# Reworked head and tail of the decoder-step kernel: earlier row replication for the first expert group, a split final gather, and a four-quadrant layout for the last 32 prompt rows

A Trainium2 kernel in raw Bass, reviewed for correctness before it was run.

## The reference

~~~python
import math
import jax, jax.numpy as jnp
from jax import lax
import numpy as np
D_MODEL = 1024
BATCH = 1
SEQ = 256
DEPTH = 2
DEC_BATCH = 8
DEC_SEQ = 4
PAST_LEN = 2048
PAGE_SIZE = 128
CHUNK = 128
A_GROUPS = 8
A_GROUP_DIM = 128
D_A = A_GROUPS * A_GROUP_DIM
D_B = D_MODEL
CONV_W = 31
N_MEM = 256
M_HEADS = 4
M_HEAD_DIM = 256
D_M = M_HEADS * M_HEAD_DIM
PEER_HEADS = 8
PEER_KEY_DIM = 128
PEER_HALF = PEER_KEY_DIM // 2
N_KEYS = 128
N_EXPERTS = N_KEYS * N_KEYS
PEER_TOPK = 16
PEER_BLOCK = 256
EPS = 1e-6
SPLITS = [D_A, 2 * D_A, 2 * D_A + D_B, 2 * D_A + 2 * D_B, 2 * D_A + 2 * D_B + D_M,
          2 * D_A + 2 * D_B + D_M + D_MODEL, 2 * D_A + 2 * D_B + D_M + 2 * D_MODEL]
D_IN = 2 * D_A + 2 * D_B + D_M + 3 * D_MODEL
kernel_name = 'hybrid_sgu_conformer_peer_decoder_step'
def _rmsnorm(x, g):
    xf = x.astype(jnp.float32)
    y = xf * lax.rsqrt(jnp.mean(xf * xf, axis=-1, keepdims=True) + EPS)
    return (y * g.astype(jnp.float32)).astype(x.dtype)
def _layernorm(x, g, b):
    xf = x.astype(jnp.float32)
    mu = jnp.mean(xf, axis=-1, keepdims=True)
    var = jnp.mean(jnp.square(xf - mu), axis=-1, keepdims=True)
    y = (xf - mu) * lax.rsqrt(var + EPS)
    return (y * g.astype(jnp.float32) + b.astype(jnp.float32)).astype(x.dtype)
def _spatial_gate(u, v, ws, bs, ln_g, ln_b):
    n, t, _ = u.shape
    L = min(t, CHUNK)
    nc = t // L
    vn = _layernorm(v, ln_g, ln_b)
    vc = vn.reshape(n, nc, L, A_GROUPS, A_GROUP_DIM)
    w = jnp.tril(ws[:, :L, :L])
    s = jnp.einsum('gts,ncsgd->nctgd', w, vc) + bs[:, :L].T[None, None, :, :, None]
    return u * s.reshape(n, t, D_A), vn
def _causal_depthwise(x_ext, w, b):
    y = lax.conv_general_dilated(x_ext, w[:, None, :], (1,), 'VALID',
                                 dimension_numbers=('NWC', 'WIO', 'NWC'),
                                 feature_group_count=x_ext.shape[-1])
    return y + b
def _mem_attend(q, mk, mv):
    n, t, _ = q.shape
    qh = q.reshape(n, t, M_HEADS, M_HEAD_DIM)
    s = jnp.einsum('nthd,nmhd->nhtm', qh, mk).astype(jnp.float32) * (M_HEAD_DIM ** -0.5)
    p = jax.nn.softmax(s, axis=-1).astype(q.dtype)
    o = jnp.einsum('nhtm,nmhd->nthd', p, mv)
    return o.reshape(n, t, D_M)
def _mixing_sublayer(x, mem_k, mem_v, conv_past, w):
    xn = _rmsnorm(x, w['norm_mix_g'])
    h = xn @ w['w_in']
    u_a, v_a, val_b, gate_b, q_m, gl_a, gl_b, gl_m = jnp.split(h, SPLITS, axis=-1)
    y_a, vn = _spatial_gate(jax.nn.gelu(u_a, approximate=False), jax.nn.gelu(v_a, approximate=False),
                            w['a_ws'], w['a_bs'], w['a_ln_g'], w['a_ln_b'])
    glu = val_b * jax.nn.sigmoid(gate_b)
    ext = jnp.concatenate([conv_past, glu], axis=1)
    new_conv = ext[:, -(CONV_W - 1):]
    c = _causal_depthwise(ext, w['b_conv_w'], w['b_conv_b'])
    y_b = jax.nn.silu(_layernorm(c, w['b_ln_g'], w['b_ln_b']))
    y_m = _mem_attend(q_m, mem_k, mem_v)
    merged = (jax.nn.sigmoid(gl_a) * (y_a @ w['w_o_a'])
              + jax.nn.sigmoid(gl_b) * (y_b @ w['w_o_b'])
              + jax.nn.sigmoid(gl_m) * (y_m @ w['w_o_m']))
    return x + merged @ w['w_out'], vn, new_conv
def _peer(xn, wq, keys, u_tab, v_tab):
    n, t, d = xn.shape
    n_tok = n * t
    n_blk = -(-n_tok // PEER_BLOCK)
    pad = n_blk * PEER_BLOCK - n_tok
    xt = jnp.pad(xn.reshape(n_tok, d), ((0, pad), (0, 0))).reshape(n_blk, PEER_BLOCK, d)
    def block(xb):
        q = (xb @ wq).reshape(PEER_BLOCK, PEER_HEADS, 2, PEER_HALF)
        s = jnp.einsum('bhpk,hpnk->bhpn', q, keys)
        v1, i1 = lax.top_k(s[:, :, 0], PEER_TOPK)
        v2, i2 = lax.top_k(s[:, :, 1], PEER_TOPK)
        cand = (v1[..., :, None] + v2[..., None, :]).reshape(PEER_BLOCK, PEER_HEADS, PEER_TOPK * PEER_TOPK)
        cv, ci = lax.top_k(cand, PEER_TOPK)
        e1 = jnp.take_along_axis(i1, ci // PEER_TOPK, axis=-1)
        e2 = jnp.take_along_axis(i2, ci % PEER_TOPK, axis=-1)
        eid = e1 * N_KEYS + e2
        g = jax.nn.softmax(cv.astype(jnp.float32), axis=-1).astype(xb.dtype)
        hid = jax.nn.gelu(jnp.einsum('bd,bhkd->bhk', xb, u_tab[eid]), approximate=False)
        return jnp.einsum('bhk,bhkd->bd', g * hid, v_tab[eid])
    y = lax.map(block, xt)
    return y.reshape(n_blk * PEER_BLOCK, d)[:n_tok].reshape(n, t, d)
def setup_inputs(seed: int = 0) -> dict:
    key = jax.random.key(seed)
    ks = iter(jax.random.split(key, 40))
    f32 = jnp.float32
    def nrm(shape, scale):
        return jax.random.normal(next(ks), shape, f32) * scale
    def gain(shape):
        return 1.0 + 0.05 * jax.random.normal(next(ks), shape, f32)
    return {
        'x_prompt': nrm((BATCH, SEQ, D_MODEL), 1.0),
        'x_sample': nrm((DEC_BATCH, DEC_SEQ, D_MODEL), 1.0),
        'mem_prompt': nrm((BATCH, N_MEM, D_MODEL), 1.0),
        'cache_mem_k': nrm((DEPTH, DEC_BATCH, N_MEM, M_HEADS, M_HEAD_DIM), 1.0),
        'cache_mem_v': nrm((DEPTH, DEC_BATCH, N_MEM, M_HEADS, M_HEAD_DIM), 1.0),
        'state_conv': nrm((DEPTH, DEC_BATCH, CONV_W - 1, D_B), 0.5),
        'norm_mix_g': gain((DEPTH, D_MODEL)),
        'w_in': nrm((DEPTH, D_MODEL, D_IN), D_MODEL ** -0.5),
        'a_ln_g': gain((DEPTH, D_A)),
        'a_ln_b': nrm((DEPTH, D_A), 0.02),
        'a_ws': nrm((DEPTH, A_GROUPS, CHUNK, CHUNK), 0.5 * CHUNK ** -0.5),
        'a_bs': gain((DEPTH, A_GROUPS, CHUNK)),
        'b_conv_w': nrm((DEPTH, CONV_W, D_B), CONV_W ** -0.5),
        'b_conv_b': nrm((DEPTH, D_B), 0.02),
        'b_ln_g': gain((DEPTH, D_B)),
        'b_ln_b': nrm((DEPTH, D_B), 0.02),
        'mem_norm_g': gain((DEPTH, D_MODEL)),
        'w_mem_k': nrm((DEPTH, D_MODEL, D_M), D_MODEL ** -0.5),
        'w_mem_v': nrm((DEPTH, D_MODEL, D_M), D_MODEL ** -0.5),
        'w_o_a': nrm((DEPTH, D_A, D_MODEL), D_A ** -0.5),
        'w_o_b': nrm((DEPTH, D_B, D_MODEL), D_B ** -0.5),
        'w_o_m': nrm((DEPTH, D_M, D_MODEL), D_M ** -0.5),
        'w_out': nrm((DEPTH, D_MODEL, D_MODEL), 0.5 * D_MODEL ** -0.5),
        'norm_ffn_g': gain((DEPTH, D_MODEL)),
        'peer_wq': nrm((DEPTH, D_MODEL, PEER_HEADS * PEER_KEY_DIM), D_MODEL ** -0.5),
        'peer_keys': nrm((DEPTH, PEER_HEADS, 2, N_KEYS, PEER_HALF), PEER_HALF ** -0.5),
        'peer_u': nrm((DEPTH, N_EXPERTS, D_MODEL), D_MODEL ** -0.5),
        'peer_v': nrm((DEPTH, N_EXPERTS, D_MODEL), (PEER_HEADS * PEER_TOPK) ** -0.5),
        'final_norm_g': gain((D_MODEL,)),
    }
def reference(x_prompt, x_sample, mem_prompt, cache_mem_k, cache_mem_v, state_conv,
              norm_mix_g, w_in, a_ln_g, a_ln_b, a_ws, a_bs, b_conv_w, b_conv_b, b_ln_g, b_ln_b,
              mem_norm_g, w_mem_k, w_mem_v, w_o_a, w_o_b, w_o_m, w_out,
              norm_ffn_g, peer_wq, peer_keys, peer_u, peer_v, final_norm_g):
    xp, xs = x_prompt, x_sample
    n_p, n_mem = mem_prompt.shape[0], mem_prompt.shape[1]
    mk_p, mv_p, conv_p, conv_s, chunk_v_s = [], [], [], [], []
    for l in range(DEPTH):
        lw = {'norm_mix_g': norm_mix_g[l], 'w_in': w_in[l], 'a_ln_g': a_ln_g[l], 'a_ln_b': a_ln_b[l],
              'a_ws': a_ws[l], 'a_bs': a_bs[l], 'b_conv_w': b_conv_w[l], 'b_conv_b': b_conv_b[l],
              'b_ln_g': b_ln_g[l], 'b_ln_b': b_ln_b[l], 'w_o_a': w_o_a[l], 'w_o_b': w_o_b[l],
              'w_o_m': w_o_m[l], 'w_out': w_out[l]}
        mem_n = _rmsnorm(mem_prompt, mem_norm_g[l])
        kp = (mem_n @ w_mem_k[l]).reshape(n_p, n_mem, M_HEADS, M_HEAD_DIM)
        vp = (mem_n @ w_mem_v[l]).reshape(n_p, n_mem, M_HEADS, M_HEAD_DIM)
        zero_past = jnp.zeros((xp.shape[0], CONV_W - 1, D_B), xp.dtype)
        xp, _, cp = _mixing_sublayer(xp, kp, vp, zero_past, lw)
        xp = xp + _peer(_rmsnorm(xp, norm_ffn_g[l]), peer_wq[l], peer_keys[l], peer_u[l], peer_v[l])
        xs, vns, cs = _mixing_sublayer(xs, cache_mem_k[l], cache_mem_v[l], state_conv[l], lw)
        xs = xs + _peer(_rmsnorm(xs, norm_ffn_g[l]), peer_wq[l], peer_keys[l], peer_u[l], peer_v[l])
        mk_p.append(kp)
        mv_p.append(vp)
        conv_p.append(cp)
        conv_s.append(cs)
        chunk_v_s.append(vns)
    y_prompt = _rmsnorm(xp, final_norm_g)
    y_sample = _rmsnorm(xs, final_norm_g)
    new_mem_k_prompt = jnp.stack(mk_p)
    new_mem_v_prompt = jnp.stack(mv_p)
    new_conv_prompt = jnp.stack(conv_p)
    new_conv_sample = jnp.stack(conv_s)
    new_chunk_v_sample = jnp.stack(chunk_v_s)
    return (y_prompt, y_sample, new_mem_k_prompt, new_mem_v_prompt, new_conv_prompt, new_conv_sample, new_chunk_v_sample)
_drawn_inputs = setup_inputs
def setup_inputs(seed=0):
    import zlib
    import numpy as np
    out = dict(_drawn_inputs(seed))
    spreads = {}
    factors = {'a_ln_b': 2.787,
     'a_bs': 4.172,
     'b_conv_b': 4.812,
     'b_ln_g': 3.731,
     'b_ln_b': 8.0,
     'norm_ffn_g': 3.812}
    for name, (base, spread) in spreads.items():
        noise = np.random.default_rng([zlib.crc32(name.encode()), seed]).standard_normal(out[name].shape)
        drawn = base * np.exp(spread * noise) if base else spread * noise
        out[name] = __import__('jax').numpy.asarray(drawn.astype(out[name].dtype))
    for name, factor in factors.items():
        out[name] = (out[name] * factor).astype(out[name].dtype)
    return out
~~~

## The kernel before

This version passed the check below.

Parts that the change does not touch are left out, as marked.

~~~python
from contextlib import ExitStack
import numpy as np
import concourse.bass as bass
from concourse import mybir
F32 = mybir.dt.float32
U32 = mybir.dt.uint32
ALU = mybir.AluOpType
ACT = mybir.ActivationFunctionType
AX = mybir.AxisListType
P = 128
DEPTH = 2
D = 1024
KB = D // P
T_S = 32
NSEQ, DSEQ = 8, 4
TILES = 3
CONV_W = 31
PAST = CONV_W - 1
M = 256
HEADS, HD = 4, 256
EPS = 1e-6
PH, NK, TOPK = 8, 128, 16
NEXP = NK * NK
NEG = -3.0e38
PORTIONS = 2 * DEPTH
COLS = (P, P + T_S)
TB = ((0,), (1, 2))
GROUPS = (4, 5)
STEPS = (8, 10)
FIRST = [sum(STEPS[i % 2] for i in range(m)) for m in range(PORTIONS + 1)]
NSTEP = FIRST[PORTIONS]
PAIRS = 8
SLOTS = 5
SCORE_SLOTS = 10
GROUP = []
# ... lines 36 to 47 left out
EARLY = [(1, "glu", i) for i in range(4)]
ITEMS = [it for m in range(PORTIONS) for it in items(m) if it not in EARLY]
ITEM = {it: n for n, it in enumerate(ITEMS)}
RING = 4
WKIND = [("glu", 8), ("mk", 4), ("mv", 4), ("q", 4), ("va", 4), ("ua", 4), ("mg", 24), ("mw", 24), ("out", 4), ("wq", 4)]
GATE, OWN = (0, 4, 8, 10, 16, 18), (2, 6, 12, 14, 20, 22)
WROW = {}
# ... lines 55 to 57 left out
NW = len(WROW)
PER = dict(
# ... lines 60 to 72 left out
RUN = ("ids", "cmax", "gexp", "scaled", "dots", "gel", "diag", "v_used", "xrep", "xadd")
# ... lines 74 to 118 left out
PLACE = []
# ... lines 120 to 126 left out
LEAD, TAIL = 2, 10
DENSE = ("glu", "mk", "mv", "q", "O", "va", "ua", "sg", "mg", "gt", "pr", "mt", "out")
TURN = []
# ... lines 130 to 153 left out
def build(nc, x_in, consts_in, mem_in, cache_in, state_in, w_in, small_in, vecs_in, fing_in, ws_in, wss_in,
          keys_in, uv_in, y_out, memk_out, memv_out, convp_out, convs_out, vn_out):
    with ExitStack() as ctx:
        def sb(name, shape, dt=F32):
            return ctx.enter_context(nc.sbuf_tensor(name, shape, dt))
        def sem(name):
            return ctx.enter_context(nc.semaphore(name))
        S = {name: sem("s_" + name) for name in tuple(PER) + RUN}
        w_landed = [sem(f"w_landed{i}") for i in range(RING)]
        uv_landed = [sem(f"uv_landed{i}") for i in range(SLOTS)]
        x_landed = [sem(f"x_landed{t}") for t in range(TILES)]
        early_landed = [sem(f"early_landed{i}") for i in range(len(EARLY))]
        consts_landed, small_landed = sem("consts_landed"), sem("small_landed")
        mem_landed, state_landed, ws_landed = sem("mem_landed"), sem("state_landed"), sem("ws_landed")
        k_stored, v_stored, k_landed, v_landed = sem("k_stored"), sem("v_stored"), sem("k_landed"), sem("v_landed")
        fing_landed, y_rows = sem("fing_landed"), sem("y_rows")
        spread_landed = sem("spread_landed")
        conv_stored, vn_stored, y_stored = sem("conv_stored"), sem("vn_stored"), sem("y_stored")
        sq_y, ms_y, rt_y, one_set = sem("sq_y"), sem("ms_y"), sem("rt_y"), sem("one_set")
        uv_region = sb("uv", [P, 2 * SLOTS * 2 * D])
        uvbuf = [uv_region[:, 2 * D * i:2 * D * (i + 1)] for i in range(2 * SLOTS)]
        ring_region = sb("ring", [P, RING * 2 * D])
        ring = [ring_region[:, 2 * D * i:2 * D * (i + 1)] for i in range(RING)]
        x = sb("x", [P, TILES, D])
        consts = sb("consts", [P, 2 * P + 32 + 16])
        ident, ones = consts[:, 0:P], consts[:, P:2 * P]
        fold = consts[:, 2 * P:2 * P + 32]
        iota16 = consts[:, 2 * P + 32:2 * P + 48]
        small = sb("small", [P, KB * CONV_W + 5 * KB])
# ... lines 183 to 185 left out
        BS, LN_G, LN_B, FFN_G = (slice(32 * i, 32 * i + KB) for i in range(4))
# ... lines 187 to 203 left out
        seqz_own = ext_s_flat[:, 0:260 * NSEQ].rearrange("p (n x) -> p n x", n=NSEQ)[:, :, 0:256].rearrange(
            "p n (b c) -> p n b c", b=8)[:, :, :, 0:4]
        sg = sb("sg", [P, 2, COLS[1]])
        rb = sb("rb", [P, COLS[1]])
        turn_rows = sg[:, 0, 0:P]
        taps_s = merged_flat[:, 0:T_S * CONV_W].rearrange("p (n t w) -> p n t w", n=NSEQ, t=DSEQ)
        phase = sb("phase", [P, 4 * D])
        xrep = [sb(f"xrep{i}", [P, D]) for i in range(2)]
        xr_own = [phase[:, 0:D], phase[0:T_S, D:2 * D]]
        xr_first = [xrep[1][:, :], xrep[0][0:T_S, :]]
        kT = phase[:, 0:2 * D].rearrange("p (c t) -> p c t", c=KB)
        vmem = phase[:, 2 * D:4 * D].rearrange("p (m d) -> p m d", m=2)
        vn = [phase[:, 0:D], phase[0:T_S, D:2 * D]]
        wsT = phase[:, 2 * D:3 * D].rearrange("p (g t) -> p g t", g=KB)
        wsS = phase[0:T_S, 3 * D:3 * D + KB * T_S].rearrange("p (g t) -> p g t", g=KB)
        csq = [phase[:, 0:KB * n].rearrange("p (c t) -> p c t", c=KB) for n in COLS]
        gate_rows = [phase[:, D + 512 * i:D + 512 * (i + 1)] for i in range(2)]
        pqT = phase[:, 0:KB * COLS[1]].rearrange("p (c t) -> p c t", c=KB)
        xnf_s = phase[0:T_S, KB * COLS[1]:KB * COLS[1] + D]
# ... lines 223 to 235 left out
        gsum, grec, ncmax = cut(1), cut(1), cut(1)
        diag = sb("diag", [P, 4, 2, 32])
        gated_fold = sb("gated_fold", [P, 2 * PAIRS, 32])
        stat = sb("stat", [P, 60])
        ssq, msq, rt, rstd = (stat[:, 3 * i:3 * i + 3] for i in range(4))
        rsum, rmax, nmax, rinv = (stat[:, 12 + 2 * i:14 + 2 * i] for i in range(4))
        mv = stat[:, 20:26].rearrange("p (t c) -> p t c", t=3)
        bnst = stat[:, 26:38]
        one, root_one = stat[:, 50:51], stat[:, 51:52]
        lnv, lrt, lrs = (stat[:, 38 + 2 * i:40 + 2 * i] for i in range(3))
        idx_u = sb("idx_u", [P, 112], U32)
        ids = idx_u[:, 0:32]
        top_i = idx_u[:, 32:64]
        cand_i = idx_u[:, 64:80]
        ab_u = idx_u[:, 80:112]
        bank = [ctx.enter_context(nc.psum_tensor(f"bank{i}", [P, 512], F32)) for i in range(8)]
        vbank, turn, s_bank, t_bank = bank[0:2], bank[2:5], bank[5:7], bank[7]
        def score_bank(m, k):
            return (t_bank, turn[1] if m else vbank[1]) if k % 2 else s_bank
        block = ctx.enter_context(nc.Block())
        ROWS = (P, T_S)
# ... lines 257 to 270 left out
        def _(sp):
# ... lines 272 to 290 left out
            for m in range(PORTIONS):
# ... lines 292 to 300 left out
                for n, it in enumerate(items(m)):
# ... lines 302 to 311 left out
                    if p == 1 and n == 8:
                        sp.wait_ge(S["pe_xt"], at("pe_xt", m, 3))
                        sp.wait_ge(S["pe_sc"], at("pe_sc", m, 0))
                        sp.wait_ge(k_stored, 16 * (l + 1))
                        sp.dma_start(phase[:, 0:2 * D], memk_out[rows_l, :]).then_inc(k_landed, 16)
                    load(*it)
                    kind, i = it[1:]
# ... lines 319 to 323 left out
                    if p == 0 and (kind, i) == ("mv", 2):
                        sp.wait_ge(S["kt"], at("kt", m, 4))
                        sp.dma_start(memk_out[rows_l, :], phase[:, 0:2 * D]).then_inc(k_stored, 16)
                    if p == 0 and (kind, i) == ("va", 3):
                        sp.wait_ge(S["vm"], at("vm", m, 4))
                        sp.dma_start(memv_out[rows_l, :], phase[:, 2 * D:4 * D]).then_inc(v_stored, 16)
                    if m == 0 and (kind, i) == ("mv", 0):
                        for i, rows in enumerate((LN_G, LN_B)):
                            sp.dma_start(ln_rows[i], vecs_in[rows, :].rearrange("k c -> (k c)").unsqueeze(0).to_broadcast([P, D])).then_inc(
                                spread_landed, 16)
                        for _, _, c in EARLY:
                            r = WROW["glu", c]
                            sp.dma_start(uvbuf[6 + c], w_in[P * r:P * (r + 1), :]).then_inc(early_landed[c], 16)
                    if p == 0 and (kind, i) == ("out", 0):
                        sp.wait_ge(S["pe_sgu"], at("pe_sgu", m + 1, 0))
                        sp.dma_start(phase[:, 2 * D:4 * D], memv_out[rows_l, :]).then_inc(v_landed, 16)
                    if (kind, i) == (("mg", 2), ("ck", 5))[p]:
                        sp.wait_ge(S["pe_o"], at("pe_o", m, 4))
# ... lines 342 to 347 left out
                        sp.dma_start(vn_out[T_S * l:T_S * (l + 1), :], vn[1]).then_inc(vn_stored, 16)
            sp.wait_ge(S["pe_sc"], at("pe_sc", PORTIONS, 0))
            sp.dma_start(fing, fing_in).then_inc(fing_landed, 16)
            sp.wait_ge(y_rows, 1)
            sp.dma_start(y_out[:, 0:D], y_rows_buf[0]).then_inc(y_stored, 16)
            sp.wait_ge(y_rows, 2)
            sp.dma_start(y_out[0:T_S, 2 * D:3 * D], y_rows_buf[2]).then_inc(y_stored, 16)
            sp.wait_ge(y_rows, 3)
            sp.dma_start(y_out[0:96, D:2 * D], y_rows_buf[1][0:96]).then_inc(y_stored, 16)
            for n in range(2):
                sp.wait_ge(y_rows, 4 + n)
                sp.dma_start(y_out[96:P, D + 512 * n:D + 512 * (n + 1)], y_rows_buf[1][96:P, 512 * n:512 * (n + 1)]).then_inc(y_stored, 16)
            sp.wait_ge(k_stored, DEPTH * 16)
            sp.wait_ge(v_stored, DEPTH * 16)
            sp.wait_ge(conv_stored, DEPTH * 32)
            sp.wait_ge(vn_stored, DEPTH * 16)
            sp.wait_ge(y_stored, 16 * (TILES + 2))
        @block.gpsimd
        def _(pool):
            def gather(t):
                s, k, b = t // PAIRS, t % PAIRS, t % SLOTS
                pool.wait_ge(S["ids"], s + 1)
                if t in (3, 4):
                    pool.wait_ge(S["pe_glu"], at("pe_glu", 1, 4 * (t - 2)))
                if t >= SLOTS:
                    pool.wait_ge(S["v_used"], t - SLOTS + 1)
                for i in range(2):
                    c = 16 * (s % 2) + 2 * k + i
                    nc.gpsimd.indirect_dma_start(
                        out=uvbuf[2 * b + i], out_offset=None, in_=uv_in,
                        in_offset=bass.IndirectOffsetOnAxis(ap=ids[:, c:c + 1], axis=0),
                    ).then_inc(uv_landed[b], 16)
            def mixing(m):
                l, p = m // 2, m % 2
                place = PLACE[p]
                yield place["tr"]
                if m:
                    pool.wait_ge(S["conv"], at("conv", m, 0))
                if p == 0:
                    if m:
                        pool.wait_ge(conv_stored, 32 * l)
                    nc.gpsimd.memset(ext_p[:, :, 0:PAST], 0.0).then_inc(S["head"], 1)
                else:
                    pool.wait_ge(S["glu"], at("glu", m, 0))
                    nc.gpsimd.tensor_copy(ext_p[:, :, 0:PAST], ext_p[:, :, P:P + PAST]).then_inc(S["head"], 1)
                if p:
                    yield place["va1"]
                    pool.wait_ge(S["conv_s"], at("conv_s", m, 1))
                    pool.wait_ge(conv_stored, 32 * (l + 1))
                    nc.gpsimd.memset(ext_s_flat[:, 0:256 * NSEQ], 0.0).then_inc(S["seq_zero"], 1)
                    pool.wait_ge(S["seq_zero"], at("seq_zero", m, 1))
                    pool.wait_ge(S["q"], at("q", m, 4))
                    nc.gpsimd.tensor_copy(seqz_own, yMA[:, :, P:P + T_S].rearrange("p b (n t) -> p n b t", n=NSEQ)).then_inc(S["qz"], 1)
                yield place["mg3" if p else "pr0"]
                pool.wait_ge(ws_landed, 48 * l + (48 if p else 16))
                nc.gpsimd.affine_select(out=wsT, in_=wsT, compare_op=ALU.is_ge, fill=0.0, base=0,
                                        pattern=[[0, KB], [1, P]], channel_multiplier=-1).then_inc(S["ws_masked"], 1)
# ... lines 405 to 421 left out
        def _(act):
            def A(out, in_, func, name, bias=0.0, scale=1.0, accum=None):
                ins = nc.scalar.activation(out, in_, func, bias=bias, scale=scale, **({} if accum is None else {"accum_out": accum}))
                return ins.then_inc(S[name], 1)
            def norm_rows(m):
                if m >= 2:
                    act.wait_ge(S["pe_sc"], at("pe_sc", m, 0))
                for i, t in enumerate(TB[m % 2]):
                    r = ROWS[i]
                    act.wait_ge(x_landed[t], 16)
                    if m >= 2:
                        act.wait_ge(S["xadd"], sum(GROUPS[j % 2] for j in range(m - 1)))
                    A((xr_first if m == 1 else xr_own)[i], x[0:r, t], ACT.Square, "sq", accum=ssq[0:r, t:t + 1])
                for i, t in enumerate(TB[m % 2]):
# ... lines 436 to 438 left out
            def mixing(m):
# ... lines 440 to 444 left out
                for c in range(KB):
# ... lines 446 to 452 left out
                    if p == 0 and c == 1:
                        act.wait_ge(mem_landed, 16 * (l + 1))
                        act.wait_ge(S["pe_xt"], at("pe_xt", m, 2))
                        A(kT, memT, ACT.Square, "memsq")
                    if p == 0 and c == (4 if m == 0 else 3):
# ... lines 458 to 579 left out
                if p:
# ... lines 581 to 585 left out
                    A(yMA[:, :, P:P + T_S].rearrange("p (h d) t -> p h d t", h=HEADS),
                      t_bank[:, 0:256].rearrange("p (d h t) -> p h d t", d=2, h=HEADS), ACT.Copy, "o_s")
                def gates(first, last):
                    for c in range(first, last):
                        yield place[f"mg{c + 1 if c % 8 == 0 else c}"]
# ... lines 591 to 667 left out
                    n = FIRST[m] + k
                    act.wait_ge(S["pe_sc"], at("pe_sc", m, k + 1))
                    if n >= SCORE_SLOTS:
                        act.wait_ge(S["cmax"], n - SCORE_SLOTS + 1)
                    for b in range(2):
                        ins = nc.scalar.activation(scores[:, n % SCORE_SLOTS, NK * b:NK * (b + 1)], score_bank(m, k)[b][:, 0:NK], ACT.Copy)
                    ins.then_inc(S["score"], 1)
                for i in range(4):
                    yield place[f"wq{i}"]
                    act.wait_ge(S["pe_wq"], at("pe_wq", m, i + 1))
                    A(pqT[:, 2 * i:2 * i + 2, 0:nt], two(turn[i % 3], nt), ACT.Copy, "pq")
                    if i == 1:
                        yield from score(0)
                for k in range(1, STEPS[p]):
                    yield from score(k)
            def repeat_rows(gg, i):
                m, t, _, r0 = GROUP[gg]
                if i == 0:
                    act.wait_ge(S["xfrow"], at("xfrow", m + 1, 0))
                    if gg == 0:
                        act.wait_ge(S["pe_xt"], at("pe_xt", 1, 3))
                    if gg >= 2:
                        act.wait_ge(S["dots"], 2 * PAIRS * (gg - 1))
                ins = nc.scalar.activation(xrep[gg % 2][32 * i:32 * (i + 1), :], xnf[1 if t == 2 else 0][r0:r0 + 32], ACT.Copy)
                if i == 3:
                    ins.then_inc(S["xrep"], 1)
            def gate_exp(s):
                act.wait_ge(S["cmax"], s + 1)
                A(gexp, cand_v, ACT.Exp, "gexp", bias=ncmax, accum=gsum)
            def diags(t):
# ... lines 698 to 700 left out
                if t >= 4:
                    act.wait_ge(S["v_used"], t - 3)
                for i in range(2):
                    c = 2 * k + i
                    ins = nc.scalar.activation(diag[:, t % 4, i], gated_fold[:, c], ACT.Copy, scale=gel[:, 16 * (s % 2) + c:16 * (s % 2) + c + 1])
                ins.then_inc(S["diag"], 1)
            before = sum(GROUPS[i % 2] for i in range(PORTIONS - 1))
            def final(t, rows, groups):
                act.wait_ge(S["pe_sc"], at("pe_sc", PORTIONS, 0))
                act.wait_ge(S["xadd"], groups)
                nc.scalar.activation(y_rows_buf[t][rows], x[rows, t], ACT.Square, accum_out=ssq[rows, t:t + 1]).then_inc(sq_y, 1)
            def final_root(t, rows, j):
                act.wait_ge(ms_y, j + 1)
                nc.scalar.activation(rt[rows, t:t + 1], msq[rows, t:t + 1], ACT.Sqrt).then_inc(rt_y, 1)
            act.wait_ge(one_set, 1)
            nc.scalar.activation(root_one, one, ACT.Sqrt)
            stepper(mixing(0))(1e9)
            for i in range(4):
                repeat_rows(0, i)
            gate_exp(0)
            first = stepper(mixing(1))
            for m in range(PORTIONS):
                mix = first if m == 0 else stepper(mixing(m + 1)) if m + 1 < PORTIONS else None
                for u in range(PAIRS * STEPS[m % 2]):
                    t = PAIRS * FIRST[m] + u
                    s, k = t // PAIRS, t % PAIRS
                    act.wait_ge(S["dots"], t + 1)
                    c = 16 * (s % 2) + 2 * k
# ... lines 729 to 737 left out
                        final(0, slice(0, P), before)
                        final_root(0, slice(0, P), 0)
                    if m == PORTIONS - 1 and u == 24:
                        final(2, slice(0, T_S), before + 1)
                        final_root(2, slice(0, T_S), 1)
                    if m == PORTIONS - 1 and u == 70:
                        final(1, slice(0, 96), before + 4)
                        final_root(1, slice(0, 96), 2)
            nc.scalar.activation(root_one, one, ACT.Sqrt)
            final(1, slice(96, P), before + 5)
            final_root(1, slice(96, P), 3)
        @block.vector
        def _(dve):
            V = nc.vector
            def norm_rows(m):
                for i, t in enumerate(TB[m % 2]):
                    r = ROWS[i]
                    dve.wait_ge(S["sq"], at("sq", m, i + 1))
                    V.tensor_scalar(msq[0:r, t:t + 1], ssq[0:r, t:t + 1], 1.0 / D, EPS, ALU.mult, ALU.add).then_inc(S["ms"], 1)
                for i, t in enumerate(TB[m % 2]):
                    r = ROWS[i]
# ... lines 759 to 761 left out
                    if m == 0:
                        V.tensor_scalar(turn_rows, ident, rstd[0:r, t:t + 1], None, ALU.mult).then_inc(S["xrow"], 1)
                        continue
                    V.tensor_scalar((xr_first if m == 1 else xr_own)[i], x[0:r, t], rstd[0:r, t:t + 1], None, ALU.mult).then_inc(S["xrow"], 1)
            def mixing(m):
                l, p = m // 2, m % 2
# ... lines 768 to 797 left out
                for i in range(2):
                    dve.wait_ge(S["pe_xt"], at("pe_xt", m, i + 1))
                    V.tensor_tensor(xnT[:, 4 * i:4 * i + 4, 0:P], turn[i][:, :].rearrange("p (k t) -> p k t", k=4),
                                    g_mix[:, 4 * i:4 * i + 4].unsqueeze(2).to_broadcast([P, 4, P]), ALU.mult).then_inc(S["xnt"], 1)
                if p:
                    dve.wait_ge(S["pe_xt"], at("pe_xt", m, 3))
                    V.tensor_tensor(xnT[:, :, P:P + T_S], turn[2][:, 0:256].rearrange("p (k t) -> p k t", k=8),
                                    g_mix.unsqueeze(2).to_broadcast([P, KB, T_S]), ALU.mult).then_inc(S["xnt"], 1)
                for c in range(KB):
                    yield place[f"glu{c}"]
# ... lines 808 to 823 left out
                    if m == 0 and c == 2:
                        dve.wait_ge(S["memsq"], 1)
                        V.tensor_reduce(rb_mem, kT.rearrange("p c t -> p t c"), AX.X, ALU.add).then_inc(S["memred"], 1)
                    if p == 0 and c == (4 if m == 0 else 2):
                        dve.wait_ge(S["pe_memsq"], at("pe_memsq", m, 1))
                        V.tensor_scalar(rb_mem, s_bank[0][:, 0:M], 1.0 / D, EPS, ALU.mult, ALU.add).then_inc(S["memvar"], 1)
                    if p == 0 and c == (5 if m == 0 else 4):
                        dve.wait_ge(S["rt_mem"], at("rt_mem", m, 1))
# ... lines 832 to 836 left out
                def att_max(h):
# ... lines 838 to 841 left out
                    dve.drain()
                    V.tensor_scalar(nmax[:, j:j + 1], rmax[:, j:j + 1], -HD ** -0.5, None, ALU.mult).then_inc(S["nm"], 1)
                def att_norm(h):
                    j = h % 2
                    dve.wait_ge(S["pexp"], at("pexp", m, h + 1))
                    V.reciprocal(rinv[:, j:j + 1], rsum[:, j:j + 1])
                    dve.drain()
                    V.tensor_scalar(prob[j], prob[j], rinv[:, j:j + 1], None, ALU.mult).then_inc(S["p"], 1)
                def beside(name, taps):
                    yield place[name]
                    conv(taps)
                def max_sample(j):
                    dve.wait_ge(S["pe_sk"], at("pe_sk", m, 4 * j + 4))
                    V.tensor_reduce(rmax[:, j:j + 1], s_bank[j][:, 0:M], AX.X, ALU.max)
                    dve.drain()
                    V.tensor_scalar(nmax[:, j:j + 1], rmax[:, j:j + 1], -HD ** -0.5, None, ALU.mult).then_inc(S["nm_s"], 1)
                def norm_sample(j):
                    dve.wait_ge(S["pexp_s"], at("pexp_s", m, j + 1))
                    V.reciprocal(rinv[:, j:j + 1], rsum[:, j:j + 1])
                    dve.drain()
                    V.tensor_scalar(prob[j], prob[j], rinv[:, j:j + 1], None, ALU.mult).then_inc(S["p_s"], 1)
                if p == 0:
                    yield from beside("mk0", 2)
# ... lines 865 to 887 left out
                else:
# ... lines 889 to 891 left out
                    ys = yB[:, :, P:nt]
                    V.tensor_tensor(ys, ys, conv_b.unsqueeze(2).to_broadcast([P, KB, T_S]), ALU.add).then_inc(S["conv_s"], 1)
                    yield from beside("q0", 1)
                    yield from att_max(0)
# ... lines 896 to 1009 left out
                def sum_blocks(of):
                    V.tensor_reduce(rb[:, 0:nt], of.rearrange("p c t -> p t c"), AX.X, ALU.add).then_inc(S["cred"], 1)
                def centre():
                    yield place["csum"]
                    dve.wait_ge(S["pe_csum"], at("pe_csum", m, 1))
                    V.scalar_tensor_tensor(out=yB[:, :, 0:nt], in0=s_bank[0][:, 0:nt].unsqueeze(1).to_broadcast([P, KB, nt]), scalar=-1.0 / D,
                                           in1=yB[:, :, 0:nt], op0=ALU.mult, op1=ALU.add).then_inc(S["cd"], 1)
                def norm_c():
                    yield place["csq"]
                    dve.wait_ge(S["pe_csq"], at("pe_csq", m, 1))
                    V.tensor_scalar(rb[:, 0:nt], t_bank[:, 0:nt], 1.0 / D, EPS, ALU.mult, ALU.add).then_inc(S["cvar"], 1)
                    dve.wait_ge(S["rt_c"], at("rt_c", m, 1))
                    V.reciprocal(rb[:, 0:nt], rb[:, 0:nt])
                    dve.drain()
                    V.tensor_tensor(yB[:, :, 0:nt], yB[:, :, 0:nt], rb[:, 0:nt].unsqueeze(1).to_broadcast([P, KB, nt]), ALU.mult).then_inc(S["cn"], 1)
                if p == 0:
                    yield from gated_rows(0, 4)
# ... lines 1027 to 1069 left out
                for i, t in enumerate(tiles):
                    r = ROWS[i]
                    dve.wait_ge(S["sq_f"], at("sq_f", m, i + 1))
                    V.tensor_scalar(msq[0:r, t:t + 1], ssq[0:r, t:t + 1], 1.0 / D, EPS, ALU.mult, ALU.add).then_inc(S["ms_f"], 1)
                dve.wait_ge(S["pe_ffn"], at("pe_ffn", m, 1))
                for i, t in enumerate(tiles):
# ... lines 1076 to 1085 left out
            def top16(vals, idx, src, scratch):
# ... lines 1087 to 1093 left out
                V.max_index(idx[:, 8:16], vals[:, 8:16], scratch)
            def pick_half(s, half):
                if half == 0:
                    m = next(i for i in range(PORTIONS) if s < FIRST[i + 1])
# ... lines 1098 to 1101 left out
            def pick_pairs():
# ... lines 1103 to 1108 left out
                dve.drain()
                V.tensor_scalar(ncmax, cand_v[:, 0:1], -1.0, None, ALU.mult).then_inc(S["cmax"], 1)
            def pick_experts(s, l):
                V.tensor_scalar(ab_u[:, 0:16], cand_i, 4, None, ALU.logical_shift_right)
# ... lines 1113 to 1119 left out
                dve.drain()
                for half in range(2):
                    part = oh3[:, 16 * half:16 * half + 16]
                    V.tensor_tensor(part, part, top_if[:, 16 * half:16 * half + 16].unsqueeze(1).to_broadcast([P, 16, 16]), ALU.mult)
                dve.drain()
                V.tensor_reduce(pick_k, oh3, AX.X, ALU.add)
                dve.drain()
                V.scalar_tensor_tensor(out=eid_f, in0=pick_k[:, 0:16], scalar=float(NK), in1=pick_k[:, 16:32], op0=ALU.mult, op1=ALU.add)
                dve.drain()
                V.tensor_scalar(ids[:, 16 * (s % 2):16 * (s % 2) + 16], eid_f, float(NEXP * l), None, ALU.add).then_inc(S["ids"], 1)
            def gates(s):
                dve.wait_ge(S["gexp"], s + 1)
                V.reciprocal(grec, gsum)
                dve.drain()
                V.tensor_scalar(gate[:, 16 * (s % 2):16 * (s % 2) + 16], gexp, grec, None, ALU.mult)
                dve.drain()
            def dots(t):
                s, k, b = t // PAIRS, t % PAIRS, t % SLOTS
                gg = s // 2
                if k == 0 and s % 2 == 0:
                    dve.wait_ge(S["xrep"], gg + 1)
                dve.wait_ge(uv_landed[b], 32 * (t // SLOTS + 1))
                for i in range(2):
                    c = 16 * (s % 2) + 2 * k + i
                    u = uvbuf[2 * b + i][:, 0:D]
                    ins = V.tensor_tensor_reduce(out=u, in0=u, in1=xrep[gg % 2][:, :], scale=1.0, scalar=0.0,
                                                 op0=ALU.mult, op1=ALU.add, accum_out=hid[:, c:c + 1])
                ins.then_inc(S["dots"], 1)
            def scale_fold(s, half):
                c = 16 * (s % 2) + 8 * half
                if s:
                    dve.wait_ge(S["diag"], PAIRS * (s - 1) + 4 * half + 4)
                V.tensor_tensor(gated_fold[:, 8 * half:8 * half + 8], fold.unsqueeze(1).to_broadcast([P, 8, 32]),
                                gate[:, c:c + 8].unsqueeze(2).to_broadcast([P, 8, 32]), ALU.mult).then_inc(S["scaled"], 1)
            def add_group(gg):
                m, t, _, r0 = GROUP[gg]
                dve.wait_ge(S["v_used"], 2 * PAIRS * (gg + 1))
                for i in range(2):
                    if i:
                        dve.drain()
                    for n in range(2):
                        xs = x[r0:r0 + 32, t, 512 * n:512 * (n + 1)]
                        ins = V.tensor_tensor(xs, xs, vbank[gg % 2][32 * (2 * i + n):32 * (2 * i + n + 1), :], ALU.add)
                ins.then_inc(S["xadd"], 1)
            def final(t, rows, j):
                dve.wait_ge(sq_y, j + 1)
                V.tensor_scalar(msq[rows, t:t + 1], ssq[rows, t:t + 1], 1.0 / D, EPS, ALU.mult, ALU.add).then_inc(ms_y, 1)
                dve.wait_ge(rt_y, j + 1)
                V.reciprocal(rstd[rows, t:t + 1], rt[rows, t:t + 1])
                dve.drain()
                dve.wait_ge(fing_landed, 16)
                for n in range(2):
                    cols = slice(512 * n, 512 * (n + 1))
                    ins = V.scalar_tensor_tensor(out=y_rows_buf[t][rows, cols], in0=x[rows, t, cols], scalar=rstd[rows, t:t + 1],
                                                 in1=fing[rows, cols], op0=ALU.mult, op1=ALU.mult)
                    if n == 1 or j == 3:
                        ins.then_inc(y_rows, 1)
            def layer(s):
                return next(i for i in range(PORTIONS) if s < FIRST[i + 1]) // 2
            V.memset(one, 1.0).then_inc(one_set, 1)
            dve.wait_ge(consts_landed, 16)
            stepper(mixing(0))(1e9)
            pick_half(0, 0)
            pick_half(0, 1)
            pick_pairs()
            pick_experts(0, 0)
            first = stepper(mixing(1))
            first(PLACE[1]["tr"])
            gates(0)
            scale_fold(0, 0)
            scale_fold(0, 1)
            pick_half(1, 0)
            pick_half(1, 1)
            for m in range(PORTIONS):
                mix = first if m == 0 else stepper(mixing(m + 1)) if m + 1 < PORTIONS else None
                for u in range(PAIRS * STEPS[m % 2]):
                    t = PAIRS * FIRST[m] + u
                    s, k = t // PAIRS, t % PAIRS
                    dots(t)
                    if k == 0 and s + 1 < NSTEP:
                        pick_pairs()
                    elif k == 1 and s + 1 < NSTEP:
# ... lines 1202 to 1215 left out
                        add_group(s // 2 - 1)
                    if mix:
                        mix(reach(m + 1, u - 1))
                    if m == PORTIONS - 1 and u == 20:
                        final(0, slice(0, P), 0)
                    if m == PORTIONS - 1 and u == 24:
                        final(2, slice(0, T_S), 1)
                    if m == PORTIONS - 1 and u == 70:
                        final(1, slice(0, 96), 2)
            add_group(len(GROUP) - 1)
            final(1, slice(96, P), 3)
        @block.tensor
        def _(pe):
            MM = nc.tensor.matmul
            def weights(m, kind, i):
                pe.wait_ge(*landed(m, kind, i))
                return buf(m, kind, i).rearrange("p (k c) -> p k c", k=KB)
            def down(out, w, b, rhs):
                for k in range(KB):
                    ins = MM(out, w[:, k, P * b:P * (b + 1)], rhs(k), start=k == 0, stop=k == KB - 1)
# ... lines 1236 to 1240 left out
            def across_sample(out, lhs, w):
# ... lines 1242 to 1244 left out
                return ins
            def transposes(rows, rows_s, name, m, ready):
                p = m % 2
                for i in range(2):
# ... lines 1249 to 1257 left out
            def mixing(m):
# ... lines 1259 to 1265 left out
                if m == 0:
                    pe.wait_ge(S["xrow"], 1)
                    for i in range(2):
                        for k in range(4):
                            ins = MM(turn[i][:, P * k:P * (k + 1)], x[:, 0, P * (4 * i + k):P * (4 * i + k + 1)], turn_rows, start=True, stop=True)
                        ins.then_inc(S["pe_xt"], 1)
                elif m >= 2:
                    transposes(*xr_own, "pe_xt", m, "xrow")
# ... lines 1274 to 1278 left out
                for c in range(KB):
# ... lines 1280 to 1285 left out
                    if m == 0 and c == 4:
                        pe.wait_ge(S["memred"], 1)
                        MM(s_bank[0][:, 0:M], ones, rb_mem, start=True, stop=True).then_inc(S["pe_memsq"], 1)
                    if m == 2 and c == 2:
                        pe.wait_ge(S["memsq"], at("memsq", m, 1))
# ... lines 1291 to 1669 left out
                    yield from score(k)
            def values(t):
                s, k, b = t // PAIRS, t % PAIRS, t % SLOTS
                gg = s // 2
                first, last = s % 2 == 0 and k == 0, s % 2 == 1 and k == PAIRS - 1
                if first and gg >= 2:
                    pe.wait_ge(S["xadd"], gg - 1)
                pe.wait_ge(S["diag"], t + 1)
                pe.wait_ge(uv_landed[b], 32 * (t // SLOTS + 1))
                for i in range(2):
                    for n in range(2):
                        c = 32 * (2 * i + n)
                        ins = MM(vbank[gg % 2][c:c + 32, :], diag[:, t % 4, i], uvbuf[2 * b + i][:, D + 512 * n:D + 512 * (n + 1)],
                                 start=first, stop=last)
                ins.then_inc(S["v_used"], 1)
            pe.wait_ge(consts_landed, 16)
            stepper(mixing(0))(1e9)
            first = stepper(mixing(1))
            first(PLACE[1]["glu2"])
            for m in range(PORTIONS):
                mix = first if m == 0 else stepper(mixing(m + 1)) if m + 1 < PORTIONS else None
                for u in range(PAIRS * STEPS[m % 2]):
                    values(PAIRS * FIRST[m] + u)
                    if mix:
                        mix(max(reach(m + 1, u), PLACE[1]["glu3"]) if m == 0 else reach(m + 1, u))
def kernel(**inputs):
    import concourse.bacc as bacc
    from concourse.bass_utils import run_bass_kernel_spmd
    I = {k: np.asarray(v) for k, v in inputs.items()}
    L = DEPTH
    def cols(w):
        return w.reshape(KB, P, -1).transpose(1, 0, 2)
    xs = I["x_sample"].reshape(T_S, D)
    x_rows = np.stack([I["x_prompt"][0, :P], I["x_prompt"][0, P:], np.concatenate([xs] * 4)], axis=1)
    consts = np.concatenate([np.eye(P), np.ones((P, P)), np.tile(np.eye(32), (4, 1)), np.tile(np.arange(16), (P, 1))], axis=1).astype(np.float32)
# ... lines 1705 to 1757 left out
    args = {k: nc.dram_tensor(k, a.shape, mybir.dt.from_np(a.dtype), kind="ExternalInput").ap() for k, a in arrays.items()}
    args.update({k: nc.dram_tensor(k, s, F32, kind="ExternalOutput").ap() for k, s in outs.items()})
# ... lines 1760 to 1771 left out
~~~

## The change

The change shortens the two ends of the pipeline. At the start, the sample rows' scratch moves out of `xrep[0]` into an idle gather buffer, so ScalarE can replicate the first group's rows inside `mixing(0)`, and VectorE picks step 1 before it waits on the first gate. At the end, the last gather is split into u and v halves so that the dot products start sooner. The last group's values are accumulated as four 256-column quarters on four partition quadrants, so the final add, RMS norm and store run on all 128 partitions.

~~~diff
--- before.py
+++ after.py
@@ -169,8 +169,9 @@
         fing_landed, y_rows = sem("fing_landed"), sem("y_rows")
         spread_landed = sem("spread_landed")
         conv_stored, vn_stored, y_stored = sem("conv_stored"), sem("vn_stored"), sem("y_stored")
         sq_y, ms_y, rt_y, one_set = sem("sq_y"), sem("ms_y"), sem("rt_y"), sem("one_set")
+        pe_last, u_landed = sem("pe_last"), sem("u_landed")
         uv_region = sb("uv", [P, 2 * SLOTS * 2 * D])
         uvbuf = [uv_region[:, 2 * D * i:2 * D * (i + 1)] for i in range(2 * SLOTS)]
         ring_region = sb("ring", [P, RING * 2 * D])
         ring = [ring_region[:, 2 * D * i:2 * D * (i + 1)] for i in range(RING)]
@@ -209,9 +210,9 @@
         taps_s = merged_flat[:, 0:T_S * CONV_W].rearrange("p (n t w) -> p n t w", n=NSEQ, t=DSEQ)
         phase = sb("phase", [P, 4 * D])
         xrep = [sb(f"xrep{i}", [P, D]) for i in range(2)]
         xr_own = [phase[:, 0:D], phase[0:T_S, D:2 * D]]
-        xr_first = [xrep[1][:, :], xrep[0][0:T_S, :]]
+        xr_first = [xrep[1][:, :], uvbuf[5][0:T_S, 0:D]]
         kT = phase[:, 0:2 * D].rearrange("p (c t) -> p c t", c=KB)
         vmem = phase[:, 2 * D:4 * D].rearrange("p (m d) -> p m d", m=2)
         vn = [phase[:, 0:D], phase[0:T_S, D:2 * D]]
         wsT = phase[:, 2 * D:3 * D].rearrange("p (g t) -> p g t", g=KB)
@@ -241,10 +242,14 @@
         rsum, rmax, nmax, rinv = (stat[:, 12 + 2 * i:14 + 2 * i] for i in range(4))
         mv = stat[:, 20:26].rearrange("p (t c) -> p t c", t=3)
         bnst = stat[:, 26:38]
         one, root_one = stat[:, 50:51], stat[:, 51:52]
+        x_last, fing_last, y_last, fold_last = (phase[:, 3 * D + 256 * i:3 * D + 256 * (i + 1)] for i in range(4))
+        fold_last = fold_last[:, 0:P]
+        ssq_last, msq_last, rt_last, rstd_last = (stat[:, 52 + i:53 + i] for i in range(4))
         lnv, lrt, lrs = (stat[:, 38 + 2 * i:40 + 2 * i] for i in range(3))
-        idx_u = sb("idx_u", [P, 112], U32)
+        idx_u = sb("idx_u", [P, 116], U32)
+        ids_last = idx_u[:, 112:116]
         ids = idx_u[:, 0:32]
         top_i = idx_u[:, 32:64]
         cand_i = idx_u[:, 64:80]
         ab_u = idx_u[:, 80:112]
@@ -353,25 +358,35 @@
             sp.wait_ge(y_rows, 2)
             sp.dma_start(y_out[0:T_S, 2 * D:3 * D], y_rows_buf[2]).then_inc(y_stored, 16)
             sp.wait_ge(y_rows, 3)
             sp.dma_start(y_out[0:96, D:2 * D], y_rows_buf[1][0:96]).then_inc(y_stored, 16)
-            for n in range(2):
-                sp.wait_ge(y_rows, 4 + n)
-                sp.dma_start(y_out[96:P, D + 512 * n:D + 512 * (n + 1)], y_rows_buf[1][96:P, 512 * n:512 * (n + 1)]).then_inc(y_stored, 16)
+            sp.wait_ge(y_rows, 4)
+            for q in range(4):
+                sp.dma_start(y_out[96:P, D + 256 * q:D + 256 * (q + 1)], y_last[32 * q:32 * (q + 1)]).then_inc(y_stored, 16)
             sp.wait_ge(k_stored, DEPTH * 16)
             sp.wait_ge(v_stored, DEPTH * 16)
             sp.wait_ge(conv_stored, DEPTH * 32)
             sp.wait_ge(vn_stored, DEPTH * 16)
-            sp.wait_ge(y_stored, 16 * (TILES + 2))
+            sp.wait_ge(y_stored, 16 * (TILES + 4))
         @block.gpsimd
         def _(pool):
             def gather(t):
                 s, k, b = t // PAIRS, t % PAIRS, t % SLOTS
                 pool.wait_ge(S["ids"], s + 1)
+                if t == 2:
+                    pool.wait_ge(S["pe_xt"], at("pe_xt", 1, 3))
                 if t in (3, 4):
                     pool.wait_ge(S["pe_glu"], at("pe_glu", 1, 4 * (t - 2)))
                 if t >= SLOTS:
                     pool.wait_ge(S["v_used"], t - SLOTS + 1)
+                if t == PAIRS * NSTEP - 1:
+                    for half, landed_half in ((0, u_landed), (1, uv_landed[b])):
+                        for i in range(2):
+                            nc.gpsimd.indirect_dma_start(
+                                out=uvbuf[2 * b + i][:, D * half:D * (half + 1)], out_offset=None, in_=uv_in.rearrange("e (h d) -> (e h) d", h=2),
+                                in_offset=bass.IndirectOffsetOnAxis(ap=ids_last[:, 2 * half + i:2 * half + i + 1], axis=0),
+                            ).then_inc(landed_half, 16)
+                    return
                 for i in range(2):
                     c = 16 * (s % 2) + 2 * k + i
                     nc.gpsimd.indirect_dma_start(
                         out=uvbuf[2 * b + i], out_offset=None, in_=uv_in,
@@ -673,19 +688,26 @@
                         ins = nc.scalar.activation(scores[:, n % SCORE_SLOTS, NK * b:NK * (b + 1)], score_bank(m, k)[b][:, 0:NK], ACT.Copy)
                     ins.then_inc(S["score"], 1)
                 for i in range(4):
                     yield place[f"wq{i}"]
+                    if m == 0 and i == 0:
+                        repeat_rows(0, 0)
+                        repeat_rows(0, 1)
                     act.wait_ge(S["pe_wq"], at("pe_wq", m, i + 1))
                     A(pqT[:, 2 * i:2 * i + 2, 0:nt], two(turn[i % 3], nt), ACT.Copy, "pq")
+                    if m == 0 and i == 0:
+                        repeat_rows(0, 2)
                     if i == 1:
                         yield from score(0)
+                    if m == 0 and i == 1:
+                        repeat_rows(0, 3)
                 for k in range(1, STEPS[p]):
                     yield from score(k)
             def repeat_rows(gg, i):
                 m, t, _, r0 = GROUP[gg]
                 if i == 0:
                     act.wait_ge(S["xfrow"], at("xfrow", m + 1, 0))
-                    if gg == 0:
+                    if gg == 1:
                         act.wait_ge(S["pe_xt"], at("pe_xt", 1, 3))
                     if gg >= 2:
                         act.wait_ge(S["dots"], 2 * PAIRS * (gg - 1))
                 ins = nc.scalar.activation(xrep[gg % 2][32 * i:32 * (i + 1), :], xnf[1 if t == 2 else 0][r0:r0 + 32], ACT.Copy)
@@ -714,10 +736,8 @@
                 nc.scalar.activation(rt[rows, t:t + 1], msq[rows, t:t + 1], ACT.Sqrt).then_inc(rt_y, 1)
             act.wait_ge(one_set, 1)
             nc.scalar.activation(root_one, one, ACT.Sqrt)
             stepper(mixing(0))(1e9)
-            for i in range(4):
-                repeat_rows(0, i)
             gate_exp(0)
             first = stepper(mixing(1))
             for m in range(PORTIONS):
                 mix = first if m == 0 else stepper(mixing(m + 1)) if m + 1 < PORTIONS else None
@@ -743,10 +763,12 @@
                     if m == PORTIONS - 1 and u == 70:
                         final(1, slice(0, 96), before + 4)
                         final_root(1, slice(0, 96), 2)
             nc.scalar.activation(root_one, one, ACT.Sqrt)
-            final(1, slice(96, P), before + 5)
-            final_root(1, slice(96, P), 3)
+            act.wait_ge(S["xadd"], before + 5)
+            nc.scalar.activation(y_last, x_last, ACT.Square, accum_out=ssq_last).then_inc(sq_y, 1)
+            act.wait_ge(ms_y, 4)
+            nc.scalar.activation(rt_last, msq_last, ACT.Sqrt).then_inc(rt_y, 1)
         @block.vector
         def _(dve):
             V = nc.vector
             def norm_rows(m):
@@ -1125,8 +1147,11 @@
                 V.tensor_reduce(pick_k, oh3, AX.X, ALU.add)
                 dve.drain()
                 V.scalar_tensor_tensor(out=eid_f, in0=pick_k[:, 0:16], scalar=float(NK), in1=pick_k[:, 16:32], op0=ALU.mult, op1=ALU.add)
                 dve.drain()
+                if s == NSTEP - 1:
+                    for half in range(2):
+                        V.tensor_scalar(ids_last[:, 2 * half:2 * half + 2], eid_f[:, 14:16], 2.0, float(2 * NEXP * l + half), ALU.mult, ALU.add)
                 V.tensor_scalar(ids[:, 16 * (s % 2):16 * (s % 2) + 16], eid_f, float(NEXP * l), None, ALU.add).then_inc(S["ids"], 1)
             def gates(s):
                 dve.wait_ge(S["gexp"], s + 1)
                 V.reciprocal(grec, gsum)
@@ -1137,9 +1162,12 @@
                 s, k, b = t // PAIRS, t % PAIRS, t % SLOTS
                 gg = s // 2
                 if k == 0 and s % 2 == 0:
                     dve.wait_ge(S["xrep"], gg + 1)
-                dve.wait_ge(uv_landed[b], 32 * (t // SLOTS + 1))
+                if t == PAIRS * NSTEP - 1:
+                    dve.wait_ge(u_landed, 32)
+                else:
+                    dve.wait_ge(uv_landed[b], 32 * (t // SLOTS + 1))
                 for i in range(2):
                     c = 16 * (s % 2) + 2 * k + i
                     u = uvbuf[2 * b + i][:, 0:D]
                     ins = V.tensor_tensor_reduce(out=u, in0=u, in1=xrep[gg % 2][:, :], scale=1.0, scalar=0.0,
@@ -1171,10 +1199,26 @@
                 for n in range(2):
                     cols = slice(512 * n, 512 * (n + 1))
                     ins = V.scalar_tensor_tensor(out=y_rows_buf[t][rows, cols], in0=x[rows, t, cols], scalar=rstd[rows, t:t + 1],
                                                  in1=fing[rows, cols], op0=ALU.mult, op1=ALU.mult)
-                    if n == 1 or j == 3:
-                        ins.then_inc(y_rows, 1)
+                ins.then_inc(y_rows, 1)
+            def last_rows():
+                for q in range(4):
+                    rows, cols = slice(32 * q, 32 * (q + 1)), slice(256 * q, 256 * (q + 1))
+                    V.tensor_copy(x_last[rows], x[96:P, 1, cols])
+                    V.tensor_copy(fing_last[rows], fing[rows, cols])
+                V.tensor_copy(fold_last.rearrange("p (a b) -> p a b", a=4), fold.unsqueeze(1).to_broadcast([P, 4, 32]))
+                dve.drain()
+            def last_norm():
+                gg = len(GROUP) - 1
+                dve.wait_ge(S["v_used"], 2 * PAIRS * (gg + 1))
+                V.tensor_tensor(x_last, x_last, vbank[gg % 2][:, 0:256], ALU.add).then_inc(S["xadd"], 1)
+                dve.wait_ge(pe_last, 1)
+                V.tensor_scalar(msq_last, s_bank[0][:, 0:1], 1.0 / D, EPS, ALU.mult, ALU.add).then_inc(ms_y, 1)
+                dve.wait_ge(rt_y, 4)
+                V.reciprocal(rstd_last, rt_last)
+                dve.drain()
+                V.scalar_tensor_tensor(out=y_last, in0=x_last, scalar=rstd_last, in1=fing_last, op0=ALU.mult, op1=ALU.mult).then_inc(y_rows, 1)
             def layer(s):
                 return next(i for i in range(PORTIONS) if s < FIRST[i + 1]) // 2
             V.memset(one, 1.0).then_inc(one_set, 1)
             dve.wait_ge(consts_landed, 16)
@@ -1184,13 +1228,13 @@
             pick_pairs()
             pick_experts(0, 0)
             first = stepper(mixing(1))
             first(PLACE[1]["tr"])
+            pick_half(1, 0)
+            pick_half(1, 1)
             gates(0)
             scale_fold(0, 0)
             scale_fold(0, 1)
-            pick_half(1, 0)
-            pick_half(1, 1)
             for m in range(PORTIONS):
                 mix = first if m == 0 else stepper(mixing(m + 1)) if m + 1 < PORTIONS else None
                 for u in range(PAIRS * STEPS[m % 2]):
                     t = PAIRS * FIRST[m] + u
@@ -1221,10 +1265,10 @@
                     if m == PORTIONS - 1 and u == 24:
                         final(2, slice(0, T_S), 1)
                     if m == PORTIONS - 1 and u == 70:
                         final(1, slice(0, 96), 2)
-            add_group(len(GROUP) - 1)
-            final(1, slice(96, P), 3)
+                        last_rows()
+            last_norm()
         @block.tensor
         def _(pe):
             MM = nc.tensor.matmul
             def weights(m, kind, i):
@@ -1675,8 +1719,16 @@
                 if first and gg >= 2:
                     pe.wait_ge(S["xadd"], gg - 1)
                 pe.wait_ge(S["diag"], t + 1)
                 pe.wait_ge(uv_landed[b], 32 * (t // SLOTS + 1))
+                if gg == len(GROUP) - 1:
+                    for i in range(2):
+                        for q in range(4):
+                            c = D + 256 * q
+                            ins = MM(vbank[gg % 2][32 * q:32 * (q + 1), 0:256], diag[:, t % 4, i], uvbuf[2 * b + i][:, c:c + 256],
+                                     start=first and i == 0, stop=last and i == 1)
+                    ins.then_inc(S["v_used"], 1)
+                    return
                 for i in range(2):
                     for n in range(2):
                         c = 32 * (2 * i + n)
                         ins = MM(vbank[gg % 2][c:c + 32, :], diag[:, t % 4, i], uvbuf[2 * b + i][:, D + 512 * n:D + 512 * (n + 1)],
@@ -1691,8 +1743,10 @@
                 for u in range(PAIRS * STEPS[m % 2]):
                     values(PAIRS * FIRST[m] + u)
                     if mix:
                         mix(max(reach(m + 1, u), PLACE[1]["glu3"]) if m == 0 else reach(m + 1, u))
+            pe.wait_ge(sq_y, 4)
+            MM(s_bank[0][:, 0:1], fold_last, ssq_last, start=True, stop=True).then_inc(pe_last, 1)
 def kernel(**inputs):
     import concourse.bacc as bacc
     from concourse.bass_utils import run_bass_kernel_spmd
     I = {k: np.asarray(v) for k, v in inputs.items()}
~~~

## The check

The check is the build for the chip, then a run in the instruction-level simulator with its race detector on. The run must end, and the outputs must be finite and agree with the reference within bounds. The ways it can end:

A. it passes
B. a data race: two accesses to the same memory (SBUF, PSUM or DRAM) that nothing orders, a PSUM bank conflict among them
C. a semaphore race: a wait that different increments can meet, or an increment or clear that is not ordered with a wait and can change what the wait sees
D. deadlock or hang: instructions wait on each other for ever, whether the build finds the cycle, the simulator stops, or the run times out
E. NaN or inf turns up in an output or on the way
F. wrong values: finite, but they differ from the reference by more than the check allows
G. a read of memory that was never written or still holds another tile's data, or an access out of bounds
H. the build refuses the kernel: no space, an operand or instruction that the hardware rules do not allow, or a check of the builder such as low-precision accumulation
I. the chip stops the program with an error

## The review, before the run

**Constants.** `NSTEP` = 8+10+8+10 = 36, so there are 288 gathers and the last is t = 287. `len(GROUP)` = 18, the last `gg` is 17 and `before` = 13. The finals at u = 24 and u = 70 imply that tile 2 is the first group of the last portion and rows 96:128 of tile 1 the last.

**`xr_first[1]` in `uvbuf[5]`.** ScalarE and VectorE write it and PE transposes it. The next writer is the gather with 2·b+i = 5, which is t = 2. It now has `pool.wait_ge(S["pe_xt"], at("pe_xt", 1, 3))`, and the third increment is the sample transpose. The early weights use `uvbuf[6..9]`, so they do not overlap. The added wait closes no cycle. The old `repeat_rows(0)` already needed `pe_xt(1,3)` before `dots(0)`, and `gather(3)` already waited on `pe_glu` of portion 1. What remains is whether `ln_rows`, not shown, sits in `uvbuf[5]`.

**`xrep`.** `xrep[0]` no longer holds `xr_first`, so group 0 can drop the `pe_xt` wait. `xrep[1]` still holds it, and the wait moved to `gg == 1`. All four `repeat_rows(0, ·)` calls run in portion 0 and the fourth increments `xrep`. They wait on `xfrow`, which precedes `pe_wq` in the data flow, so there is no deadlock.

**`pick_half(1, ·)` before `gates(0)`.** ScalarE makes all eight portion-0 scores without waiting on `cmax` (n < 10). `cand_v` and `ncmax` are rewritten only by the `pick_pairs` in the loop, which still follows the `gexp` wait in `gates(0)`.

**Split gather.** 287 % 5 = 2 and 287 // 5 = 57, so the values wait for 32·58 on `uv_landed[2]`. Slot 2 receives 58 gathers of 32 each, the last from the v halves. `u_landed` gets 2·16 = 32, which is what `dots` waits for. `dots` writes only columns 0:D while the v half lands in D:2D. The index is 2·eid + 2·NEXP·l + half, at most 65535 and exact in fp32, and it matches rows of `(e h) d`. `ids_last` is written before the VectorE instruction that increments `ids`. Columns 14:16 are k = 7.

**Last group in PSUM.** `vbank[1]` is free after `xadd` ≥ 16, as before. Each quadrant gets `start` once, on i = 0 of the first pair, and the i = 1 matmul accumulates. The Trainium skill's PSUM page says that `first_mm` clears per bank and 32-partition quadrant, so the four groups do not disturb each other. Quadrant q holds columns 256q to 256q+255, matching `x_last` and `fing_last`. Only 0:256 is read, and all 128 partitions of it are written.

**Tail chain.** `v_used` reaches 288 = 2·8·18, then `xadd` 18, `sq_y` 4, `pe_last` 1, `ms_y` 4, `rt_y` 4, `y_rows` 4. Each wait is on another engine's earlier work, so there is no cycle. `fold_last[p, j]` is 1 where p ≡ j mod 32, so the matmul sums the four quarters and puts the sum on every partition. `s_bank[0]` was last drained by ScalarE, which precedes `sq_y` in its own order. `y_stored` counts 3+4 = 7 = `TILES + 4`.

**Same-engine hazards.** `last_rows` ends in a drain. `rstd_last` is drained before use. `y_last` is scratch for the Square, and VectorE overwrites it only after `rt_y`.

**Phase overlay.** `x_last` to `fold_last` use `phase[:, 3D:4D]` from u = 70. The visible earlier users, `vmem` and `wsS`, are consumed in `mixing(3)`. `pqT` and `xnf_s` end at 2304. The definitions of `fing` and `y_rows_buf` are not shown. If either lay in 3D:4D, the copies would destroy it or race with a store. Starting at 3·D suggests that this quarter was chosen because it is free.

**Space.** `idx_u` grows by 16 bytes per partition and `stat` 52:56 fits within 60 columns.

The place that deserves the least trust is the `phase[:, 3D:4D]` overlay, followed by the reuse of `uvbuf[5]`. Every visible line closes both.

Chances: A 79%, B 8%, C 1%, D 3%, E 1%, F 4%, G 1%, H 2%, I 1%.

Forecast: A

## The result

The version passed the check. It also gave the right result on a Trainium2 chip.

## Which parts matter

Each of these was run through the same check:

- the change without its part at lines 357 to 370 (from `for n in range(2):`) of the kernel before: failed with a data race ("RaceCondition: Single-core race (core 0) / WRITE(uv) without proper synchronization with prior op READ(uv) which is PE instruction #708, but this WRITE is only synchronized with PE instructions through #667. The current op is SDMA packets on SWDGE queue 0 (qPoolDynamic) engines 0,1,2,3,4,5,6,7,8,9,10,11,12,13,14,15 (#5 on engine 0). / Prior Instruction I-12337 :  PE Matmult wait:S[s_xrow]>=3 out=[dt.float32@bank4_set:[[512, 128], [1, 32]]] in=[dt.float32@consts_set:[[304, 32], [1, 32]], dt.float32@uv_set+10240:[[20480, 32], [1, 128]]] start_tensor_calc=T")
- the change without its part at lines 1191 to 1695 (from `pick_half(1, 0)`) of the kernel before: read memory that it had not written, or went out of bounds ("RuntimeError: Attempt to read data for sbuf tensor stat (id: 28) accessed memory that's uninitialized")

## Why

**Sample-row scratch in a gather slot.** `xr_first[1]` is now `uvbuf[5][0:T_S, 0:D]`. ScalarE and VectorE write it, and PE reads it in the portion-1 transposes. The next writer is the gather with 2·b+i = 5, which is t = 2, i = 1. Only the new `pool.wait_ge(S["pe_xt"], at("pe_xt", 1, 3))` under `if t == 2:` sets PE's read before that write.

A run decides this. Without the part that holds this wait, the check reported a race: a write to `uv` on the Pool queue against a PE matmul read at `uv_set+10240`, over 32 partitions. Since 10240 = 5·2048, that is `uvbuf[5]`. The matmul waits for `s_xrow` ≥ 3, which is portion 0's one increment plus portion 1's two, so it is the sample-row transpose. The same part, lines 357 to 370, also held the new stores and their count (the split gather comes after line 373), but the race report names this buffer.

**Tail chain.** ScalarE's Sqrt reads `msq_last`, which VectorE writes in `last_norm`. Without the part that holds the calls of `last_rows` and `last_norm`, the quarter matmuls and the closing PE matmul, the check reported an uninitialised read in `stat`. The code explains it. The old `final(1, slice(96, P), 3)` still gives the fourth `ms_y`, so ScalarE passes `act.wait_ge(ms_y, 4)` and reads stat column 53, which nothing wrote. A count that adds up does not show that the right column was filled.

In the full version the order is `v_used` 288, `xadd` 18, `sq_y` 4, `pe_last` 1, `ms_y` 4, `rt_y` 4, `y_rows` 4. Each wait is on a different engine from the one that increments. `final` now raises `y_rows` once per call, so 3 + 1 = 4 matches `sp.wait_ge(y_rows, 4)`. Seven stores give 16·7 = `16 * (TILES + 4)`. Leaving the old `n == 1 or j == 3` would change nothing for j below 3, but waiting for a fifth `y_rows` would hang (not run).

**Split gather.** For t = 287, b = 2 and the count is 32·58. Slot 2 receives 58 fills, t = 2, 7, …, 287. The last fill sends 32 to `u_landed` and 32 to `uv_landed[2]`, so `dots` and `values` each wait for their own half. In the gather buffer `dots` overwrites only columns 0:D, so it may run while the v half lands in D:2D. The largest index is 2·16383 + 2·16384 + 1 = 65535, the last row of the halved table. Sending both halves to `uv_landed[2]` would leave `dots` waiting on `u_landed` for ever (not run).

**PSUM groups.** The last group puts both i into the same quadrant, with `start=first and i == 0`. The Trainium skill's page PSUM — Partial Sum Buffer says a starting matmul clears the written-bits, not the data, of its bank on the quadrants it writes. The four quadrants therefore do not disturb each other, and i = 1 accumulates. With `start=first` on both, i = 1 would replace i = 0's product in the first pair (not run). `vbank[1]` is free because PE waits for `xadd` ≥ 16.

**Sum over quarters.** `fold_last` is four copies of `fold`, so the matmul adds the four partial sums of squares of each row and leaves the total on all four partitions. Its target `s_bank[0]` was last read by ScalarE for an even-numbered score step, which comes before the fourth `sq_y` in ScalarE's own order.

**Not settled by lines shown.** `fing`, `y_rows_buf`, `ln_rows` and `xnf[0]` are defined in lines left out. That they do not clash with `phase[:, 3 * D:]`, `uvbuf[5]` or the earlier `xrep[0]` writes rests on the pass. The moved `gg == 1` wait and the moved `pick_half` calls were not tested alone.

## On a chip

The version also gave the right result on a Trainium2 chip, as the result states, so what a simulator pass leaves open was answered for that run. Whether other timings on a chip would agree rests on the waits and drains in the code; no repeated chip runs are shown.

## The review in hindsight

The forecast was right. The step that decided it was tracing the new scratch to its next writer: "The next writer is the gather with 2·b+i = 5, which is t = 2", and naming the wait that covers it. The run without that part raced on exactly that buffer.

There are two real flaws. The review ranked the `phase[:, 3D:4D]` overlay as the least trusted place and argued "Starting at 3·D suggests that this quarter was chosen because it is free". That reads safety from the look of the choice, not from an ordering line. It then ended with "Every visible line closes both", although it had just said that `fing`, `y_rows_buf` and `ln_rows` were not shown. The counts for the tail, the split gather and the quadrant groups all hold.

## What to carry to other kernels

When scratch moves into a buffer that a DMA will fill later, find the exact first fill that lands there and check that it waits for the last reader; the run without that part raced at that place. When a result moves to a new column or tile, check every reader and writer of it as well as the semaphore counts, since the second run passed its waits and still read an unwritten column. When several accumulation groups share a PSUM bank, check that no starting matmul clears the bits of a quadrant in which another group is still open.
